# A change to a kernel

A Trainium2 kernel in Tile. Each change is traced through the code before it is run; then its result is given, and at the end why.

## The inputs

From the reference program:

~~~python
D_MODEL = 1024
BATCH = 1
SEQ = 512
DEPTH = 2
CHUNK = 64
N_MIXERS = 2
HEAD_SIZE = 64
N_HEADS = D_MODEL // HEAD_SIZE
D_FF = 4 * D_MODEL
CONV_WIDTH = 3
D_DECAY_LORA = 64
D_AAA_LORA = 64
D_MV_LORA = 32
D_GATE_LORA = 160
N_CONV_LAYERS = (DEPTH + 1) // 2
N_RWKV_LAYERS = DEPTH // 2
N_VRES = max(N_RWKV_LAYERS - 1, 0)
N_MOD = 6
NORM_EPS = 1e-6
GN_EPS = 64e-5
kernel_name = "hybrid_shortconv_rwkv7_adaln_encoder"
_drawn_inputs = setup_inputs
def setup_inputs(seed: int = 0) -> dict:
    key = jax.random.key(seed)
    ks = iter(jax.random.split(key, 40))
    D = D_MODEL
    nrm = lambda shape, s: jax.random.normal(next(ks), shape, jnp.float32) * s
    uni = lambda shape, lo, hi: jax.random.uniform(next(ks), shape, jnp.float32, lo, hi)
    NC, NR, NV = N_CONV_LAYERS, N_RWKV_LAYERS, N_VRES
    return {
        "x": nrm((BATCH, SEQ, D), 1.0),
        "c": nrm((BATCH, D), 1.0),
        "norm_g": 1.0 + nrm((DEPTH, 2, D), 0.05),
        "final_g": 1.0 + nrm((D,), 0.05),
        "ada_w": nrm((DEPTH, D, N_MOD * D), 0.5 * D ** -0.5),
        "ada_b": nrm((DEPTH, N_MOD * D), 0.02),
        "conv_w_in": nrm((NC, D, 3 * D), D ** -0.5),
        "conv_w": nrm((NC, CONV_WIDTH, D), CONV_WIDTH ** -0.5),
        "conv_w_out": nrm((NC, D, D), D ** -0.5),
        "rw_mu": uni((NR, 6, D), 0.0, 1.0),
        "rw_w_rkv": nrm((NR, 3, D, D), D ** -0.5),
        "rw_w_o": nrm((NR, D, D), D ** -0.5),
        "rw_w0": uni((NR, D), -6.5, -1.5),
        "rw_w1": nrm((NR, D, D_DECAY_LORA), D ** -0.5),
        "rw_w2": nrm((NR, D_DECAY_LORA, D), 0.1 * D_DECAY_LORA ** -0.5),
        "rw_a0": nrm((NR, D), 0.1),
        "rw_a1": nrm((NR, D, D_AAA_LORA), D ** -0.5),
        "rw_a2": nrm((NR, D_AAA_LORA, D), 0.1 * D_AAA_LORA ** -0.5),
        "rw_g1": nrm((NR, D, D_GATE_LORA), D ** -0.5),
        "rw_g2": nrm((NR, D_GATE_LORA, D), D_GATE_LORA ** -0.5),
        "rw_k_k": 0.85 + nrm((NR, D), 0.05),
        "rw_k_a": 1.0 + nrm((NR, D), 0.05),
        "rw_r_k": nrm((NR, N_HEADS, HEAD_SIZE), 0.1),
        "rw_ln_w": 1.0 + nrm((NR, D), 0.05),
        "rw_ln_b": nrm((NR, D), 0.02),
        "rw_v0": 1.0 + nrm((NV, D), 0.1),
        "rw_v1": nrm((NV, D, D_MV_LORA), D ** -0.5),
        "rw_v2": nrm((NV, D_MV_LORA, D), 0.1 * D_MV_LORA ** -0.5),
        "mlp_w1": nrm((DEPTH, D, D_FF), D ** -0.5),
        "mlp_w2": nrm((DEPTH, D_FF, D), D_FF ** -0.5),
    }
def setup_inputs(seed=0):
    import zlib
    import numpy as np
    out = dict(_drawn_inputs(seed))
    spreads = {}
    factors = {'rw_w1': 8.0,
     'rw_w2': 8.0,
     'rw_a0': 8.0,
     'rw_a1': 8.0,
     'rw_a2': 8.0,
     'rw_k_k': 3.521,
     'rw_k_a': 3.091,
     'rw_ln_w': 8.0,
     'rw_ln_b': 29.266}
    for name, (base, spread) in spreads.items():
        noise = np.random.default_rng([zlib.crc32(name.encode()), seed]).standard_normal(out[name].shape)
        drawn = base * np.exp(spread * noise) if base else spread * noise
        out[name] = __import__('jax').numpy.asarray(drawn.astype(out[name].dtype))
    for name, factor in factors.items():
        out[name] = (out[name] * factor).astype(out[name].dtype)
    return out
~~~

## The kernel

This version passes the check below. Parts that the changes do not touch are left out, as marked.

~~~python
import math
from contextlib import ExitStack
from itertools import islice
import concourse.bass as bass
import concourse.tile as tile
from concourse import mybir
from concourse.masks import make_identity
from concourse._compat import with_exitstack
F32 = mybir.dt.float32
F32R = mybir.dt.float32r
AF = mybir.ActivationFunctionType
ALU = mybir.AluOpType
PSUM = bass.MemoryType.PSUM
DRAM = bass.MemoryType.DRAM
P = 128
D = 1024
T = 512
KB = D // P
NFF = 4
C0 = math.exp(-0.5)
NBIG, NTMP, NRAW, NCV = 34, 9, 2, 3
NPRE, NLAST, NFIRST, KCHAIN = 7, 3, 3, 2
NWARM = 3
MANUAL = {mybir.EngineType.PE}
RORDER = (4, 5, 6, 7, 0, 1, 2, 3)
MSTEP, SIDE = (6.75, 6.5, 5.75, 2.75), (1.5, 1.0, 2.6, 2.2)
FILLS = 1.463, 1.0
POSTW = 0.742
STATY = 0.155
BENG = None
PLAN = "TfffffnWWsKlWsfcWKscfWscKWscfnWscsUWcscLLXcBLLXXLLXXLLXXaGAX"
# ... lines 32 to 37 stand in the diff
GLD = 0
ORDERS = ('a b2 b v k l w z y i I4 I w c d', 'i a4 b3 a3 v2 a3 a v3 k I v b3 w1 b c1 l2 w e l3 y l z d2 d c', 'a1 i a6 o9 a2 a b1 o2 k I1 o b2 I b w1 v w z1 l e z2 c1 z y d c', 'i a2 o9 a4 o1 o1 a I1 k I1 I1 o1 w3 o v1 I3 I w1 w c1 b1 b2 v3 v y3 b c6 z5 y z3 c2 l3 l d z3 z e c', 'o')
NORM_EPS = 1e-6
GN_EPS = 64e-5
VEC = {n: i for i, n in enumerate(
    ["ng00", "ng01", "ng10", "ng11", "fg"]
    + [f"ab{l}{v}" for l in range(2) for v in range(6)]
    + ["cw0", "cw1", "cw2"] + [f"mu{i}" for i in range(6)]
    + ["w0", "a0", "kk", "ka", "rk", "lnw", "lnb"])}
NVEC = len(VEC)
@with_exitstack
def trunk(ctx: ExitStack, tc: tile.TileContext, x_in, vec_in, c_in, ada0, ada, cin_a, wmain,
          l1_in, g1_in, l2_in, g2_in, out, stop=None):
    nc = tc.nc
    V, A, G, PE = nc.vector, nc.scalar, nc.gpsimd, nc.tensor
    ENGS = dict(A=None, V=V, G=G)
    const = ctx.enter_context(tc.tile_pool(name="const", bufs=1))
    ps = ctx.enter_context(tc.tile_pool(name="ps", bufs=8, space=PSUM))
    dram = ctx.enter_context(tc.tile_pool(name="dram", bufs=1, space=DRAM))
# ... lines 57 to 61 left out
    def bank(shape=(P, T)):
        return ps.tile(list(shape), F32, tag="ps", name=f"ps{uid()}")
    def sm(shape, bufs=2):
        return const.tile(list(shape), F32, tag="s" + "_".join(map(str, shape)), name=f"sm{uid()}", bufs=bufs)
    def big(shape=(P, 2, T), dt=F32R):
# ... lines 67 to 69 left out
    def tmp(dt=F32):
        return pool.tile([P, T], dt, tag="t", name=f"t{uid()}", bufs=NTMP)
    def pair():
        t = big()
        return t[:, 0], t[:, 1]
    def blocks():
        t = [big(dt=F32) for _ in range(KB // 2)]
        return [t[k // 2][:, k % 2] for k in range(KB)]
    x = blocks()
    vec = const.tile([P, NVEC * KB], F32, name="vec")
    cj = pool.tile([P, 2, D], F32, tag="x2", name="cj", bufs=1)
    cb, junk = cj[:, 0], cj[:, 1]
    cr, cs = (big((P, D), F32) for _ in range(2))
    nc.sync.dma_start(cr, c_in.broadcast_to([P, D]))
    nc.sync.dma_start(vec, vec_in)
    for k in range(KB):
        nc.sync.dma_start(x[k], x_in[:, k * T:(k + 1) * T])
    def vv(n, k=None):
        o = VEC[n] * KB
        return vec[:, o:o + KB] if k is None else vec[:, o + k:o + k + 1]
    ident = const.tile([P, P], F32, name="ident")
    make_identity(nc, ident)
    ones = const.tile([P, P], F32, name="ones")
    G.memset(ones, 1.0)
    cmask = const.tile([P, T], F32, name="cmask")
    G.memset(cmask, 1.0)
    G.memset(cmask.rearrange("p (c t) -> p c t", t=64)[:, :, 0:1], 0.0)
    epsn = const.tile([P, 1], F32, name="epsn")
    G.memset(epsn, NORM_EPS)
    epsg = const.tile([P, 1], F32, name="epsg")
    G.memset(epsg, GN_EPS)
# ... lines 101 to 103 left out
    wst = dict(raw={}, cv={}, nraw=0, ncv=0, pos=0, behind=None)
    NW = wmain.shape[0]
    def split(dst_hi, dst_lo, src, eng=None):
        A.copy(dst_hi, src)
        return (eng or V).tensor_tensor(dst_lo, src, dst_hi.bitcast(F32), op=ALU.subtract)
    def raw(src, shape=(P, KB, P)):
        t = pool.tile(list(shape), F32, tag="raw", name=f"raw{uid()}", bufs=NRAW)
        ins = nc.sync.dma_start(t, src)
        if wst["behind"] is not None:
            behind(ins, wst["behind"])
        return t
    def w_raw(upto):
        while wst["nraw"] < min(upto, NW):
            i = wst["nraw"]
            wst["raw"][i] = raw(wmain[i].rearrange("p (k m) -> p k m", m=P))
            wst["nraw"] += 1
    def w_conv(upto, spare=False, eng=None):
        while wst["ncv"] < min(upto, NW):
            i = wst["ncv"]
            w_raw(i + 1)
            hi, lo = ((big if spare else wtile)((P, KB, P)) for _ in range(2))
            wst["last"] = split(hi, lo, wst["raw"].pop(i), G if spare else eng)
            wst["cv"][i] = (hi, lo)
            wst["ncv"] += 1
    def w_take(n):
        i = wst["pos"]
        wst["pos"] += n
        w_conv(i + n)
        return [wst["cv"].pop(i + q) for q in range(n)]
    def w_ahead():
        w_conv(wst["pos"] + NCV - 1)
        w_raw(wst["pos"] + NCV - 1 + NRAW - 1)
    FULL = slice(0, T)
    HALVES = [slice(0, T // 2), slice(T // 2, T)]
    def passes(dst, whi, wlo, ahi, alo, start, stop):
        PE.matmul(dst, whi, ahi, start=start, stop=False)
        PE.matmul(dst, whi, alo, start=False, stop=False)
        return PE.matmul(dst, wlo, ahi, start=False, stop=stop)
    def linear(n, acts, norm=None, more=0, each=lambda k, sl: None):
        ws = w_take(n)
        pt = [bank() for _ in range(n + more)]
        for sl in HALVES if norm else (FULL,):
            if more and sl.start:
                w_conv(wst["pos"] + more, eng=G)
                ws += w_take(more)
            for k in range(KB):
                if norm and sl.start:
                    norm.block(k, sl)
                each(k, sl)
                hi, lo = acts[k]
                for i in range(n):
                    passes(pt[i][:, sl], ws[i][0][:, k, :], ws[i][1][:, k, :], hi[:, sl], lo[:, sl],
                           k == 0, k == KB - 1)
                for i in range(n, len(ws)):
                    passes(pt[i], ws[i][0][:, k, :], ws[i][1][:, k, :], hi, lo, k == 0, k == KB - 1)
                if norm and sl.start == 0 and k == KCHAIN:
                    norm.chain(HALVES[1])
        w_ahead()
        return pt
    mods = {(l, v): const.tile([P, KB], F32, name=f"mod{l}{v}") for l in range(2) for v in range(6)}
    ada_units = [(l, v, m) for l in range(2) for v in ((2, 3, 4, 5) if l == 0 else range(6)) for m in range(KB)]
    ast = dict(raw={}, n=0, d=0)
    def ada_dot(l, v, m, w):
        return V.tensor_tensor_reduce(junk, w, cb, 1.0, vv(f"ab{l}{v}", m), ALU.mult, ALU.add, mods[l, v][:, m:m + 1])
    def ada_pump(n):
        for _ in range(n):
            if ast["n"] >= len(ada_units):
                return
            while ast["d"] < min(len(ada_units), ast["n"] + 2):
# ... lines 173 to 181 left out
    add = [None]
    def add_sq(acc, k, sl):
        if k == 0:
            A.activation(acc[:, sl], x[k][:, sl], AF.Square)
        else:
            w = sl.stop - sl.start
            t = tmp()
            A.activation(t[:, :w], x[k][:, sl], AF.Square)
            add[0] = V.tensor_tensor(acc[:, sl], acc[:, sl], t[:, :w], op=ALU.add)
    def new_acc():
        return tmp()
    def rstd_bcast(acc, sl):
        n = (sl.stop - sl.start) // P
        pt = bank((P, n))
        for i in range(n):
            o = sl.start + i * P
            PE.matmul(pt[:, i:i + 1], acc[:, o:o + P], ones[:, 0:1], start=True, stop=True)
        sd = sm((P, 4))
        A.activation(sd[:, :n], pt, AF.Sqrt, scale=1.0 / D, bias=epsn)
        V.reciprocal(sd[:, :n], sd[:, :n])
        dg = tmp().rearrange("p (n m) -> p n m", m=P)
        V.tensor_tensor(dg[:, :n, :], ident.unsqueeze(1).broadcast_to([P, n, P]),
                        sd[:, :n].unsqueeze(2).broadcast_to([P, n, P]), op=ALU.mult)
        pb = bank((P, n * P))
        PE.matmul(pb, ones, dg[:, :n, :], start=True, stop=True)
        return pb
    def h_block(k, sl, pb, g, sh, hi, lo=None):
        w = sl.stop - sl.start
        t = tmp()
        V.scalar_tensor_tensor(t[:, :w], x[k][:, sl], g[:, k:k + 1], pb, op0=ALU.mult, op1=ALU.mult)
        A.activation(hi[:, sl], t[:, :w], AF.Identity, bias=sh[:, k:k + 1])
        return lambda: V.scalar_tensor_tensor(lo[:, sl], t[:, :w], sh[:, k:k + 1], hi[:, sl].bitcast(F32),
                                              op0=ALU.add, op1=ALU.subtract)
    class Norm:
        def __init__(self, l, s, acc, split_h=True):
            self.l, self.s, self.acc, self.split_h, self.h, self.pb = l, s, acc, split_h, None, {}
        def chain(self, sl):
            l, s = self.l, self.s
            if self.h is None:
                self.g = const.tile([P, KB], F32, name=f"gs{l}{s}")
                V.scalar_tensor_tensor(self.g, mods[l, 3 * s + 1], 1.0, vv(f"ng{l}{s}"), op0=ALU.add, op1=ALU.mult)
                self.h = [pair() for _ in range(KB)] if self.split_h else blocks()
            self.pb[sl.start] = rstd_bcast(self.acc, sl)
        def start(self, k, sl):
            hl = self.h[k] if self.split_h else (self.h[k],)
            return h_block(k, sl, self.pb[sl.start], self.g, mods[self.l, 3 * self.s], *hl)
        def block(self, k, sl):
            rest = self.start(0, sl) if k == 0 else self.rest
            if k + 1 < KB:
                self.rest = self.start(k + 1, sl)
            rest()
    class FinalNorm:
        def __init__(self, acc):
            self.acc = acc
        def chain(self, sl):
            self.pb = rstd_bcast(self.acc, sl)
        def block(self, k, sl):
            w = sl.stop - sl.start
            t = tmp()
            V.scalar_tensor_tensor(t[:, :w], x[k][:, sl], vv("fg", k), self.pb, op0=ALU.mult, op1=ALU.mult)
            nc.sync.dma_start(out[:, k * T + sl.start:k * T + sl.stop], t[:, :w])
    def dump():
        for k in range(KB):
            nc.sync.dma_start(out[:, k * T:(k + 1) * T], x[k])
    def residual(pt, m, sl, gt):
        V.scalar_tensor_tensor(x[m][:, sl], pt[:, sl], gt[:, m:m + 1], x[m][:, sl], op0=ALU.mult, op1=ALU.add)
    def out_linear(acts, gt, nxt, side=lambda: None):
        n = NLAST
        for m in range(KB - n):
            pt = linear(1, acts)[0]
            residual(pt, m, FULL, gt)
            add_sq(nxt.acc, m, FULL)
            side()
        ws = w_take(n)
        def mm(pt, i, sl):
            for k in range(KB):
                passes(pt[:, sl], ws[i][0][:, k, :], ws[i][1][:, k, :], acts[k][0][:, sl], acts[k][1][:, sl],
                       k == 0, k == KB - 1)
        last_tiles(mm, gt, nxt)
    def last_tiles(mm, gt, nxt, spare=NFIRST):
        n = NLAST
        pt = [bank() for _ in range(n)]
        for sl in HALVES:
            for i in range(n):
                mm(pt[i], i, sl)
                if sl.start == 0 and i < spare:
                    w_conv(wst["pos"] + i + 1, True)
                residual(pt[i], KB - n + i, sl, gt)
                add_sq(nxt.acc, KB - n + i, sl)
                if sl.start:
                    for k in range(KB * i // n, KB * (i + 1) // n):
                        nxt.block(k, HALVES[0])
# ... lines 274 to 286 stand in the diff
                    hid.append(pair())
                    split(*hid[-1], r)
                    side()
            if q < NFF - 1:
                for m in range(KB):
                    residual(linear(1, hid)[0], m, FULL, gt)
                    side()
            else:
                nxt = mknext(new_acc())
                out_linear(hid, gt, nxt, side)
        return nxt
    warm = bank()
    def keep_warm(n, after=None):
        for _ in range(n):
            m = PE.matmul(warm, ones, cmask, start=True, stop=True)
            if after is not None:
                behind(m, after)
    arw = {}
    def ada_load(k):
        arw[k] = [big((P, D), F32) for _ in range(2)]
        for i in (1, 0):
            first = nc.sync.dma_start(arw[k][i], ada0[k, i])
        return first
    def weights(k):
# ... lines 311 to 313 left out
        A.copy(w[0], wr)
        return w, lambda: V.tensor_tensor(w[1], wr, w[0].bitcast(F32), op=ALU.subtract)
    g0 = const.tile([P, KB], F32, name="gs00")
    ada_load(0)
    with tc.manual_schedule(engines={mybir.EngineType.PE, mybir.EngineType.DVE, mybir.EngineType.Activation}):
        A.activation(cs, cr, AF.Sigmoid)
        V.tensor_tensor(cb, cr, cs, op=ALU.mult)
        keep_warm(NWARM)
        acc = new_acc()
        for k in range(KB):
            add_sq(acc, k, FULL)
            if k in (3, 5):
                keep_warm(2, add[0])
        A.activation(sm((P, 1)), epsn, AF.Sqrt)
        pm = bank((P, 4))
        for b in range(4):
            PE.matmul(pm[:, b:b + 1], acc[:, b * P:(b + 1) * P], ones[:, 0:1], start=True, stop=True)
        ada_dot(0, 1, 0, arw[0][1])
        keep_warm(1)
        sd = sm((P, 4))
        A.activation(sd, pm, AF.Sqrt, scale=1.0 / D, bias=epsn)
        V.reciprocal(sd, sd)
        pb = bank()
        dg = tmp()
        for b in range(4):
            c = slice(b * P, (b + 1) * P)
            V.tensor_scalar(dg[:, c], ident, sd[:, b:b + 1], None, op0=ALU.mult)
            PE.matmul(pb[:, c], ones, dg[:, c], start=True, stop=True)
# ... lines 342 to 344 left out
        pts = [bank() for _ in range(NPRE)]
        for k in range(KB):
            ada_dot(0, 0, k, arw[k][0])
            V.scalar_tensor_tensor(g0[:, k:k + 1], mods[0, 1][:, k:k + 1], 1.0, vv("ng00", k), op0=ALU.add,
                                   op1=ALU.mult)
            h.append(pair())
            lo = h_block(k, FULL, pb, g0, mods[0, 0], *h[k])
# ... lines 352 to 354 left out
            if k + 1 < KB:
                first = ada_load(k + 1)
                ada_dot(0, 1, k + 1, arw[k + 1][1])
            lo()
# ... lines 359 to 361 left out
            for a, b in ((whi, 0), (wlo, 0), (whi, 1)):
                for i in range(NPRE):
                    PE.matmul(pts[i], a[:, i * P:(i + 1) * P], h[k][b], start=k == 0 and a is whi and not b,
                              stop=k == KB - 1 and b == 1)
    wst["behind"] = first
    w_ahead()
    wst["behind"] = None
    ada_pump(1)
    ob = []
    for j in range(KB):
        pc, pv, pg = [pts[3 * j + i] if 3 * j + i < NPRE else linear(1, h)[0] for i in range(3)]
        cs = tmp()
        A.copy(cs, pc)
        u = tmp()
        V.tensor_tensor(u, cs, pv, op=ALU.mult)
        t = tmp()
        A.activation(t, u, AF.Identity, scale=vv("cw2", j))
        V.scalar_tensor_tensor(t[:, 1:], u[:, :T - 1], vv("cw1", j), t[:, 1:], op0=ALU.mult, op1=ALU.add)
        V.scalar_tensor_tensor(t[:, 2:], u[:, :T - 2], vv("cw0", j), t[:, 2:], op0=ALU.mult, op1=ALU.add)
        V.tensor_tensor(t, t, pg, op=ALU.mult)
        ob.append(pair())
        split(*ob[j], t)
        ada_pump(3)
    ada_until(0, 4)
    n01 = Norm(0, 1, new_acc())
    out_linear(ob, mods[0, 2], n01)
    if stop == "conv":
        return dump()
    blk = const.tile([P, P], F32, name="blk")
    G.memset(blk, 0.0)
    G.memset(blk[0:64, 0:64], 1.0)
    G.memset(blk[64:, 64:], 1.0)
    blkr = const.tile([P, P], F32R, name="blkr")
    V.tensor_copy(blkr, blk)
    sum2 = const.tile([64, 96], F32, name="sum2")
    for r in range(0, 64, 32):
        V.tensor_copy(sum2[r:r + 32].rearrange("p (m c) -> p m c", c=32),
                      ident[r:r + 32, r:r + 32].unsqueeze(1).broadcast_to([32, 3, 32]))
    cen = const.tile([P, P], F32, name="cen")
    V.scalar_tensor_tensor(cen, blk, -1.0 / 64, ident, op0=ALU.mult, op1=ALU.add)
    mk = const.tile([P, 2, P], F32, name="mk")
    G.memset(mk, 1.0)
    for i, op in ((0, ALU.is_gt), (1, ALU.is_ge)):
        G.affine_select(out=mk[:, i], in_=mk[:, i], pattern=[[1, P]], compare_op=op, fill=0.0, base=0,
                        channel_multiplier=-1)
    mask = const.tile([P, 2, 64], F32, name="mask")
    V.tensor_copy(mask[0:64], mk[0:64, :, 0:64])
    V.tensor_copy(mask[64:], mk[64:, :, 64:])
    omu = const.tile([P, 6, KB], F32, name="omu")
    V.tensor_scalar(omu.rearrange("p n k -> p (n k)"), vec[:, VEC["mu0"] * KB:(VEC["mu5"] + 1) * KB], -1.0, 1.0,
                    op0=ALU.mult, op1=ALU.add)
    half1 = const.tile([P, 1], F32, name="half1")
    G.memset(half1, 0.5)
    half = const.tile([P, 4, KB], F32, name="half")
    hka, oka, hw0, ha0 = (half[:, i] for i in range(4))
    for dst, n, f, o in ((hka, "ka", 0.5, 0.0), (oka, "ka", -0.5, 1.0), (hw0, "w0", 0.5, 0.0), (ha0, "a0", 0.5, 0.0)):
        V.tensor_scalar(dst, vv(n), f, o, op0=ALU.mult, op1=ALU.add)
    h = []
    def mix(n, k, sl, hi=None, lo=None, eng=None, split_now=True, eng_u=None):
        w = sl.stop - sl.start
        o = int(sl.start == 0)
        t = tmp()
        if eng_u is not None:
            eng_u.tensor_scalar(t[:, :w], h[k][:, sl], omu[:, n, k:k + 1], 0.0, op0=ALU.mult, op1=ALU.add)
        else:
            A.activation(t[:, :w], h[k][:, sl], AF.Identity, scale=omu[:, n, k:k + 1])
        def rest():
            V.scalar_tensor_tensor(t[:, o:w], h[k][:, sl.start + o - 1:sl.stop - 1], vv(f"mu{n}", k), t[:, o:w],
                                   op0=ALU.mult, op1=ALU.add)
            if hi is None:
                return t
            split(hi[:, sl], lo[:, sl], t[:, :w], eng)
        return rest() if split_now else rest
    class Mixed(Norm):
        def __init__(self, acc):
            super().__init__(1, 0, acc, split_h=False)
            self.xk = []
        def start(self, k, sl):
            if not self.xk:
                h[:] = self.h
                self.xk.extend(pair() for _ in range(KB))
            super().start(k, sl)
            return mix(2, k, sl, *self.xk[k], eng=G, split_now=False, eng_u=(V, None)[k % 2])
# ... lines 445 to 450 left out
    def by_row(dst, src, f, w):
        G.tensor_tensor(dst, src, f.unsqueeze(2).broadcast_to([P, KB, w]), op=ALU.mult)
# ... lines 453 to 476 left out
    def second_split(n):
        hi, lo = big((P, D)), big((P, D))
# ... lines 479 to 492 left out
    NCH = T // 64
# ... lines 494 to 505 left out
        (V.tensor_copy if KEYC[j] == "V" else A.copy)(kb[j][:, 0], pt)
        sq = ar[j][:, 0] if j in ar else kb[j][:, 1]
        A.activation(sq, pt, AF.Square, scale=vv("kk", j))
# ... lines 509 to 521 left out
    def inv_norms(j0, j1, after=None):
# ... lines 523 to 535 left out
    def beside(k, sl):
        mixed_products(lora, lw["wa0"][:, k], lw["wa1"][:, k], sl, k == 0, k == KB - 1, k)
    pts = linear(NFIRST, n10.xk, n10, NMORE, beside)
    for pt in pts:
        key(pt)
    gs = dram.tile([P, KB, T], F32, name="gs")
    sp = dram.tile([KB // 2, 2, P, 2 * T], F32, name="sp")
    with tc.manual_schedule(engines=MANUAL):
# ... lines 544 to 587 left out
        def scaled():
# ... lines 589 to 603 left out
            pb = bank()
# ... lines 605 to 618 left out
        def chunk_back(lag):
# ... lines 620 to 622 left out
            if not Xs:
                Xs.append(pool.tile([P, 2, 32, 32], F32, tag="x2", name="xs2", bufs=1))
# ... lines 625 to 751 left out
        He, Arb, BK, SV, pY, TI, Z = {}, {}, {}, {}, {}, {}, {}
        ob = [None] * KB
        def held(ins):
            behind(ins, gate[0])
# ... lines 756 to 775 left out
        vt, bo, vdone, xv = {}, {}, set(), []
        def v_tile(j):
            w_conv(wst["pos"] + 1)
            (whi, wlo), = w_take(1)
            pt = bank()
            for k in range(KB):
                passes(pt, whi[:, k, :], wlo[:, k, :], *xv[k], k == 0, k == KB - 1)
                yield 0.65
            w_ahead()
            if j % 2 == 0:
                t = big(dt=F32)
                vt[j], vt[j + 1] = t[:, 0], t[:, 1]
            held(A.copy(vt[j], pt))
            vdone.add(j)
        def values(g, p):
            j = 2 * g + p
            while j not in vdone:
                c = next(side)
                assert c >= 0
                yield c
            turned(j, 2, vt[j])
            yield 0.9
        def bonus(g, p):
            j = 2 * g + p
            pbn = bank()
            hi, lo = tmp(F32R), tmp(F32R)
            split(hi, lo, bo.pop(j), BENG)
            PE.matmul(pbn, blkr, hi, start=True, stop=False)
            PE.matmul(pbn, blkr, lo, start=False, stop=True)
            V.tensor_tensor(vt[j], vt[j], pbn, op=ALU.mult)
            yield 0.86
        def turned_blocks(g):
            t2 = TI[g] = big((P, 16, 64), F32)
            held(V.transpose(t2.rearrange("p u t -> p (u t)"), TT[g].rearrange("p u t -> p (u t)")))
            for o in (0, 64):
                G.memset(t2[o:o + 32, :, 32:], 0.0)
            yield 0
        def inverse_level(g):
            t2 = TI[g]
            pw = bank((P, 16, 32))
# ... lines 816 to 818 left out
            W1 = tmp().rearrange("p (u t) -> p u t", t=32)
            for o in (0, 64):
                A.copy(W1[o + 32:o + 64], pw[o + 32:o + 64])
            yield 1.0
            pt = bank((P, 16, 32))
# ... lines 824 to 826 left out
            for o in (0, 64):
                A.copy(t2[o + 32:o + 64, :, 0:32], pt[o + 32:o + 64])
            yield 1.0
        def corrected(g, p):
            z = Z.pop((g, p))
            if p == 0:
                Arb[g] = big((P, 2, NCH, 64), F32)
            for q in range(2):
                pz = bank((P, 4, 2, 64))
                cs = slice(4 * q, 4 * q + 4)
                for c in range(4):
# ... lines 838 to 840 left out
                    if c % 2:
                        yield 0.5
                for hh in range(2):
                    A.copy(BK[g, hh][rows_of(hh), p, cs], pz[rows_of(hh), :, 0])
                A.copy(Arb[g][:, p, cs], pz[:, :, 1])
        def turned(j, n, src):
            g, p = j // 2, j % 2
            pt = bank((P, 4, P))
# ... lines 849 to 853 left out
            for hh in range(2):
# ... lines 855 to 857 left out
                for par in range(2):
                    src = pt[rows_of(par), :, 64 * hh:64 * hh + 64]
                    held(A.copy(dst[:, :, par], src) if (hh ^ par) in TA[n] else V.tensor_copy(dst[:, :, par], src))
        def prestage(g, p):
# ... lines 862 to 864 left out
            bo[j] = tmp()
            V.scalar_tensor_tensor(bo[j], rt, vv("rk", j), kt, op0=ALU.mult, op1=ALU.mult)
            prb = bank((P, NCH, 64))
            for c in range(NCH):
# ... lines 869 to 871 left out
                if c % 4 == 3:
                    yield 0.85
            held(V.tensor_tensor(Z[g, p][:, :, 1], prb, mask[:, 1].unsqueeze(1).broadcast_to([P, NCH, 64]),
                                 op=ALU.mult))
            for q in range(2):
                pk = bank((P, 4, 2, 64))
                for c in range(4):
# ... lines 879 to 882 left out
                    if c % 2:
                        yield 0.67
                for hh in range(2):
                    o = rows_of(hh, True)
                    dst = H[hh][o].rearrange("p n (c t) -> p n c t", t=64)[:, :, 4 * q:4 * q + 4]
                    V.tensor_tensor(dst, pk[o].rearrange("p c n t -> p n c t"),
                                    mask[o].unsqueeze(2).broadcast_to([64, 2, 4, 64]), op=ALU.mult)
            kbv = kb[j].rearrange("p n (c t) -> p n c t", t=64)
            G.tensor_tensor(kbv, kbv, eend[g][:, p].unsqueeze(1).unsqueeze(3).broadcast_to([P, 2, NCH, 64]),
                            op=ALU.mult)
        def columns(g, p):
            j = 2 * g + p
            for n in range(2):
                turned(j, n, kb[j][:, 1 - n])
                yield 0.6
        outs_late, last_wc = [], [None]
        def step(g, c, ready):
            js = (2 * g, 2 * g + 1)
            H = lambda p, hh: He[js[p]] if hh == 0 else ar[js[p]]
            if c == 0:
                for p in range(2):
                    pY[js[p]] = bank()
            UV = pool.tile([P, 2, 2, 64], F32, tag="uv", name=f"uv{uid()}", bufs=3)
            for hh in range(2):
                o = rows_of(hh, True)
                A.copy(UV[o, hh], SV[g, hh][o, :, c])
            pt = bank((P, 2, 2, 64))
# ... lines 910 to 913 left out
            A.copy(UV[64:, 1], pt[64:, 0])
            if c == 0:
                gate[0] = wc
            for hh in range(2):
                if 0 < c < NCH - 1:
                    r = rows_of(hh)
                    G.tensor_tensor(SV[g, hh][r, :, c + 1], SV[g, hh][r, :, c],
                                    eend[g][r, :, c:c + 1].broadcast_to([64, 2, 64]), op=ALU.mult)
# ... lines 922 to 924 left out
            if outs_late:
                outs_late.pop(0)()
            yield
            if c < NCH - 1:
                for p in range(2):
                    for hh in range(2):
                        PE.matmul(pt[rows_of(hh), 1, p], BK[g, hh][:, p, c], UV[:, hh, p], start=True, stop=True)
                for hh in range(2):
                    r = rows_of(hh)
                    if c:
                        V.tensor_tensor(SV[g, hh][r, :, c + 1], SV[g, hh][r, :, c + 1], pt[r, 1], op=ALU.add)
                    else:
                        V.tensor_copy(SV[g, hh][r, :, c + 1], pt[r, 1])
            def outputs():
                for p in range(2):
                    for hh in range(2):
                        r = rows_of(hh)
                        PE.matmul(pY[js[p]][r, cuts[c]], SV[g, hh][:, p, c], H(p, hh)[:, 1, cuts[c]], start=True,
                                  stop=False)
                for p in range(2):
                    for hh in range(2):
                        r = rows_of(hh)
                        PE.matmul(pY[js[p]][r, cuts[c]], UV[r, hh, p], Arb[g][r, p, c], start=False, stop=True)
            outs_late.append(outputs)
# ... lines 949 to 1012 stand in the diff
        def weave(*gens):
            gens = list(gens)
            while gens:
                for gn in list(gens):
                    c = next(gn, None)
                    if c is None:
                        gens.remove(gn)
                    else:
                        yield c
        def order(g):
            parts = {"i": turned_blocks(g), "I": inverse_level(g)} if g < NG else {}
            if g > 1:
                parts["o"] = post(g - 2)
            for p in range(2 if g < NG else 0):
                parts["ab"[p]] = prestage(g, p)
                parts["vw"[p]] = values(g, p)
                parts["kl"[p]] = columns(g, p)
                parts["cd"[p]] = corrected(g, p)
                parts["yz"[p]] = bonus(g, p)
            def loads():
                if 2 <= g + 1 < NG:
                    gate[0] = last_wc[0]
                    even(g + 1)
                yield 0
            parts["e"] = loads()
            for e in ORDERS[g].split():
                if e[0] in parts:
                    yield from (islice(parts[e[0]], int(e[1:])) if e[1:] else parts[e[0]])
                elif e[0] == "w":
                    yield 0.6
        class Fill:
            def __init__(self, *gens):
                self.gens, self.left = list(gens), [0.0] * len(gens)
            def __call__(self, *budgets):
                for i, b in enumerate(budgets):
                    self.left[i] += b
                while True:
                    i = max(range(len(budgets)), key=lambda i: self.left[i] if self.gens[i] else -1e9)
                    if self.left[i] <= 0 or self.gens[i] is None:
                        return
                    c = next(self.gens[i], None)
                    if c is None:
                        self.gens[i] = None
                    elif c < 0:
                        self.left[i] = min(self.left[i], 0.0)
                    else:
                        self.left[i] -= c
        NG = KB // 2
        def x_back():
            xy = pool.tile([P, 2, 2, T], F32, tag="x2", name="xy", bufs=1)
            t = [xy[:, 0], xy[:, 1], big(dt=F32), big(dt=F32)]
            x[:] = [t[k // 2][:, k % 2] for k in range(KB)]
            for k in range(KB):
                held(nc.sync.dma_start(x[k], xs[:, k]))
            yield XWAIT
        nr, sub0 = KB - done["R"], subst[0]
        def beside_tile(i, mixes):
            while len(xv) < mixes:
                xv.append(pair())
                mix(3, len(xv) - 1, FULL, *xv[-1])
            if steps:
# ... lines 1074 to 1080 stand in the diff
                spill()
            gates()
            if j < 2:
                He[j] = big(dt=F32)
                nc.sync.dma_start(He[j][0:64], ar[j][0:64])
            beside_tile(i, KB * (i + 1) // nr)
        inverted()
        for i in range(NVEARLY):
            while len(vdone) <= i:
                next(side)
            beside_tile(nr + i, KB)
        assert not steps
        begin(0)
        Fill(order(0))(1e9)
        fill = Fill(None, side)
# ... lines 1096 to 1117 stand in the diff
    if stop == "mlp1":
        return dump()
_INS = ["x", "vec", "c", "ada0", "ada", "cin_a", "wmain", "l1", "g1", "l2", "g2"]
def _layout(inp):
    import numpy as np
    f = lambda n: np.asarray(inp[n])
    d = {}
    d["x"] = f("x")[0].T.reshape(KB, P, T).transpose(1, 0, 2).reshape(P, KB * T)
    d["c"] = f("c")
    vs = {"ng00": f("norm_g")[0, 0], "ng01": f("norm_g")[0, 1], "ng10": f("norm_g")[1, 0],
          "ng11": f("norm_g")[1, 1], "fg": f("final_g"),
          "w0": f("rw_w0")[0], "a0": f("rw_a0")[0], "kk": f("rw_k_k")[0], "ka": f("rw_k_a")[0],
          "rk": f("rw_r_k")[0].reshape(-1), "lnw": f("rw_ln_w")[0], "lnb": f("rw_ln_b")[0]}
    for l in range(2):
        for v in range(6):
            vs[f"ab{l}{v}"] = f("ada_b")[l, v * D:(v + 1) * D]
    for i in range(3):
        vs[f"cw{i}"] = f("conv_w")[0, i]
    for i in range(6):
        vs[f"mu{i}"] = f("rw_mu")[0, i]
    d["vec"] = np.concatenate([vs[n].reshape(KB, P).T for n in VEC], axis=1)
# ... lines 1139 to 1148 left out
    tiles = order[NPRE:]
    tiles += list(cols(f("conv_w_out")[0]))
    def mlp(l):
        up = cols(f("mlp_w1")[l])
        r = []
        for q in range(NFF):
            r += list(up[q * KB:(q + 1) * KB])
            r += list(cols(f("mlp_w2")[l, q * D:(q + 1) * D]))
        return r
    tiles += mlp(0)
    for i in (1, 0, 2):
        w = cols(f("rw_w_rkv")[0, i])
        tiles += [w[j] for j in (RORDER if i == 0 else range(KB))]
    tiles += list(f("rw_w_o")[0].reshape(KB, P, D))
    tiles += mlp(1)
    d["wmain"] = np.stack(tiles)
# ... lines 1165 to 1171 left out
def kernel(**inputs):
# ... lines 1173 to 1177 left out
    for n, a in _layout(inputs).items():
        arrays[f"in_{n}"] = a
        args.append(nc.dram_tensor(f"in_{n}", a.shape, mybir.dt.from_np(a.dtype), kind="ExternalInput").ap())
    args.append(nc.dram_tensor("out_0", (P, KB * T), F32, kind="ExternalOutput").ap())
# ... lines 1182 to 1185 left out
    return _np.ascontiguousarray(o.reshape(P, KB, T).transpose(2, 1, 0).reshape(1, T, D))
~~~

## The check

Each version is built for the chip and then run in the instruction-level simulator with its race detector on. The run must end, and the outputs must be finite and agree with the reference within bounds. A version can fail by a data race, a semaphore race, a deadlock, NaN or inf, wrong values, a read of memory that it has not written, or a refusal by the build. The simulator fills memory that was never written with NaN and refuses most reads of bytes that still belong to an earlier tile. Tile gives a tile its slot at its first write; tiles of one tag take their slots in the order in which the code first writes them, while other ready work may be reordered; a deadlock over slots is found when the kernel is built. The race detector takes semaphore waits and drains, with what follows from them, as order. Queue order serves between TensorE's matmuls and transposes, except in the row-tile case below; on another engine it does not order a compute instruction's write after an earlier compute instruction's read, whatever the distance. It also counts as data races, when nothing orders them, two engines on one PSUM bank and 32-partition quadrant, reads included; two matmuls from different row tiles of one tiling mode into one bank and quadrant; and two Pool instructions in which different Q7 cores both read or both write the same 16 partitions, the cores being counted from each operand's start partition. A wait on an engine's compute instruction covers its earlier compute instructions. Most reads of SBUF or PSUM bytes last written under another tensor's name are refused, padding included.

## Change 1, to the kernel above

~~~diff
--- before.py
+++ after.py
@@ -32,6 +32,7 @@
 NVEARLY, NSUB, USUB = 2, 7, 0.06
 G2ENG = None
 NMORE = 2
+NEARLY, NBESIDE = (3, 5), 3
 TA = (0, 1), (0, 1), (0, 1)
 XWAIT = 10.067
 KEYC = 'VAAAVAAA'
@@ -274,13 +275,13 @@
             if sl.start == 0:
                 w_ahead()
                 nxt.chain(sl)
-    def mlp(l, norm, mknext, side=lambda: None):
+    def mlp(l, norm, mknext, side=lambda: None, tiles=()):
         gt = mods[l, 5]
         for q in range(NFF):
             hid = []
             while len(hid) < KB:
                 first = q == 0 and not hid
-                for pt in linear(NFIRST if first else 1, norm.h, norm if first else None):
+                for pt in first and tiles or linear(NFIRST if first else 1, norm.h, norm if first else None):
                     r = tmp()
                     A.activation(r, pt, AF.Relu)
                     V.tensor_tensor(r, r, r, op=ALU.mult)
@@ -949,64 +950,98 @@
             if c == NCH - 1:
                 outs_late.pop(0)()
             yield
-        def post(g):
-            pv = bank((P, 4, 2, 2))
-            sqs, gts = [], []
+        normed, stepped, gts_of = set(), set(), {}
+        def post(g, sl=FULL):
+            while sl.stop < T and (g, sl.stop) not in stepped:
+                yield -1
+            first, w = sl.start == 0, sl.stop - sl.start
+            nb = w // P
+            pv = bank((P, nb, 2, 2))
+            sqs = []
+            if first:
+                gts_of[g] = [tmp() for _ in range(2)]
+                for p in range(2):
+                    held(nc.sync.dma_start(gts_of[g][p], gs[:, 2 * g + p]))
+            gts = gts_of[g]
             for p in range(2):
-                gts.append(tmp())
-                held(nc.sync.dma_start(gts[p], gs[:, 2 * g + p]))
                 sqs.append(tmp())
-                A.activation(sqs[p], pY[2 * g + p], AF.Square, scale=0.125)
+                A.activation(sqs[p][:, :w], pY[2 * g + p][:, sl], AF.Square, scale=0.125)
             for p in range(2):
                 j = 2 * g + p
                 yw = tmp()
-                A.activation(yw, pY[j], AF.Identity, scale=vv("lnw", j))
-                V.scalar_tensor_tensor(vt[j], vt[j], vv("lnb", j), gts[p], op0=ALU.add, op1=ALU.mult)
-                G.tensor_tensor(gts[p], gts[p], yw, op=ALU.mult)
+                A.activation(yw[:, :w], pY[j][:, sl], AF.Identity, scale=vv("lnw", j))
+                if first:
+                    V.scalar_tensor_tensor(vt[j], vt[j], vv("lnb", j), gts[p], op0=ALU.add, op1=ALU.mult)
+                G.tensor_tensor(gts[p][:, sl], gts[p][:, sl], yw[:, :w], op=ALU.mult)
             yield 0
             for p in range(2):
-                for b in range(4):
+                for b in range(nb):
                     PE.matmul(pv[:, b, p], sqs[p][:, b * P:(b + 1) * P], blk[:, 0:P:64], start=True, stop=True)
                     yield STATY
-            sd = const.tile([P, 2, 4, 2], F32, name=f"sd{g}")
+            sd = const.tile([P, 2, 4, 2], F32, name=f"sd{g}{sl.start}")
             for p in range(2):
-                A.activation(sd[:, p], pv[:, :, p], AF.Sqrt, bias=epsg)
-                V.reciprocal(sd[:, p], sd[:, p])
-                A.copy(sqs[p].rearrange("p (b h m) -> p b h m", b=4, h=2),
-                       sd[:, p].unsqueeze(3).broadcast_to([P, 4, 2, 64]))
-            yield POSTW
+                A.activation(sd[:, p, :nb], pv[:, :, p], AF.Sqrt, bias=epsg)
+                V.reciprocal(sd[:, p, :nb], sd[:, p, :nb])
+                A.copy(sqs[p][:, :w].rearrange("p (b h m) -> p b h m", b=nb, h=2),
+                       sd[:, p, :nb].unsqueeze(3).broadcast_to([P, nb, 2, 64]))
+            yield POSTW * nb / 4
             for p in range(2):
                 j = 2 * g + p
                 pb = bank()
-                for b in range(4):
+                for b in range(nb):
                     PE.transpose(out=pb[:, b * P:(b + 1) * P], in_=sqs[p][:, b * P:(b + 1) * P], identity=ident)
-                V.tensor_tensor(gts[p], gts[p], pb, op=ALU.mult)
-                V.tensor_tensor(gts[p], gts[p], vt[j], op=ALU.add)
-                ob[j] = pair()
-                split(*ob[j], gts[p])
-                yield 0.6
+                V.tensor_tensor(gts[p][:, sl], gts[p][:, sl], pb[:, :w], op=ALU.mult)
+                V.tensor_tensor(gts[p][:, sl], gts[p][:, sl], vt[j][:, sl], op=ALU.add)
+                if first:
+                    ob[j] = pair()
+                split(ob[j][0][:, sl], ob[j][1][:, sl], gts[p][:, sl])
+                normed.add((j, sl.stop))
+                yield 0.6 * nb / 4
         WENG = None, None, G
-        def o_part(g, nxt=None):
-            while ob[2 * g + 1] is None:
+        def o_product(ws, g, pt, m, sl):
+            for i in range(2):
+                hi, lo = ob[2 * g + i]
+                passes(pt[:, sl], ws[i][0][:, m], ws[i][1][:, m], hi[:, sl], lo[:, sl], i == 0, i == 1)
+        def o_part(g):
+            while (2 * g + 1, T) not in normed:
                 yield -1
             ws = w_take(2)
-            gt = mods[1, 2]
-            def mm(pt, m, sl):
-                for i in range(2):
-                    hi, lo = ob[2 * g + i]
-                    passes(pt[:, sl], ws[i][0][:, m], ws[i][1][:, m], hi[:, sl], lo[:, sl], i == 0, i == 1)
-            fin = nxt is not None
-            for m in range(KB - NLAST * fin):
+            for m in range(KB):
                 pt = bank()
-                mm(pt, m, FULL)
-                residual(pt, m, FULL, gt)
-                if fin:
-                    add_sq(nxt.acc, m, FULL)
+                o_product(ws, g, pt, m, FULL)
+                residual(pt, m, FULL, mods[1, 2])
                 yield 1.3
-            if fin:
-                last_tiles(lambda pt, i, sl: mm(pt, KB - NLAST + i, sl), gt, nxt)
-            else:
-                w_conv(wst["pos"] + 2, eng=WENG[g])
+            w_conv(wst["pos"] + 2, eng=WENG[g])
+        n11, wlast, wfirst, early = Norm(1, 1, new_acc()), [], [], []
+        def o_half(sl, beside=None):
+            while (2 * NG - 1, sl.stop) not in normed:
+                yield -1
+            if not wlast:
+                wlast.extend(w_take(2))
+                w_conv(wst["pos"] + NEARLY[0], True)
+            for m in range(KB):
+                pt = bank()
+                o_product(wlast, NG - 1, pt, m, sl)
+                residual(pt, m, sl, mods[1, 2])
+                add_sq(n11.acc, m, sl)
+                yield 0.75
+                if beside is not None:
+                    next(beside, None)
+        def mlp_half(n, sl, blocks):
+            while len(early) < n[1]:
+                early.append(bank())
+                wfirst.extend(w_take(1))
+            for k in range(KB):
+                if blocks:
+                    n11.block(k, sl)
+                hi, lo = n11.h[k]
+                for i in range(*n):
+                    passes(early[i][:, sl], wfirst[i][0][:, k, :], wfirst[i][1][:, k, :], hi[:, sl], lo[:, sl],
+                           k == 0, k == KB - 1)
+                yield 0.36 * (n[1] - n[0])
+        def chained(sl):
+            n11.chain(sl)
+            yield 0.5
         def chain(*gens):
             for gn in gens:
                 yield from gn
@@ -1074,7 +1109,8 @@
                 advance(sub0 + (1 - sub0) * (i + 1) / NSUB)
                 if not steps:
                     nc.sync.dma_start(sc2.rearrange("q p s t -> p q s t"), Xs[0])
-        side = chain(*(v_tile(j) for j in range(KB)), x_back(), o_part(0), o_part(1), o_part(2))
+        side = chain(*(v_tile(j) for j in range(KB)), x_back(), o_part(0), o_part(1), o_part(2),
+                     o_half(HALVES[0]), chained(HALVES[0]), mlp_half((0, NEARLY[0]), HALVES[0], True))
         for i in range(nr):
             j = r_tile()
             while done["p"] < min(done["R"], KB // 2):
@@ -1096,22 +1132,33 @@
         for g in range(NG):
             cost = 16.6 * (g + 1 < NG) + (3.0 + POSTW) * (g > 0)
             fill.gens[0], fill.left[0] = order(g + 1), 0.0
+            if g + 1 == NG:
+                fill.gens[0] = chain(fill.gens[0], post(g, HALVES[0]))
             def ready():
                 if g + 1 < NG:
                     begin(g + 1)
             f, r = cost / MSTEP[g] / 2.5, SIDE[g] / 2.5
             for c in range(NCH):
                 for i, b in enumerate(step(g, c, ready)):
+                    if c == NCH // 2 and not outs_late:
+                        stepped.add((g, T // 2))
                     b = FILLS[i]
                     fill(f * b, r * b)
             fill(1e9, 0.0)
-        Fill(post(NG - 1), side)(1e9, 1e9)
-    n11 = Norm(1, 1, new_acc())
-    for _ in o_part(NG - 1, n11):
-        pass
+        Fill(post(NG - 1, HALVES[1]), side)(1e9, 1e9)
+        w_ahead()
+        late_tiles = mlp_half((NEARLY[0], NEARLY[1]), HALVES[0], False)
+        for _ in o_half(HALVES[1], islice(late_tiles, NBESIDE)):
+            pass
+        n11.chain(HALVES[1])
+        for _ in late_tiles:
+            pass
+        for _ in mlp_half((0, NEARLY[1]), HALVES[1], True):
+            pass
+        w_ahead()
     if stop == "rwkv":
         return dump()
-    fin = mlp(1, n11, lambda acc: FinalNorm(acc))
+    fin = mlp(1, n11, lambda acc: FinalNorm(acc), tiles=early)
     fin.chain(HALVES[1])
     for k in range(KB):
         fin.block(k, HALVES[1])
~~~

### Trace

**Step 1. The diff, hunk by hunk.**
- Constants: `NEARLY, NBESIDE = (3, 5), 3`.
- `mlp`: a new parameter `tiles`; the first group of PSUM banks may come from it instead of from `linear`.
- `post(g, sl)`: works on a column range; touches `pY` banks, `pv`, `pb`, tag "t" tiles, `vt`, `ob`, and new names `sd{g}{start}`; fills `normed`.
- `o_part` loses its `nxt` arm. `o_half`, `mlp_half` and `chained` are new; they touch `wlast`, `wfirst`, five `early` banks, `n11.acc`, `n11.h`, "big" slots and converted weight slots.
- `side` gains `o_half`, `chained` and `mlp_half` on the first half.
- Main loop: `stepped` is filled at c = 4, `post(3, HALVES[0])` is chained after `order(4)`, and the tail now stands inside the manual schedule for TensorE.

**Step 2. `mlp`.** `first and tiles or linear(...)`: for l = 0 `tiles` is `()`, so `linear` runs as before. For l = 1 `early` holds five banks, then `linear(1, ...)` runs three times, giving eight `hid` pairs. The weights taken are M0..M4 through `wfirst`, then M5..M7, in `wmain` order. No index slips.

**Step 3. Is the first half of `pY` complete when `post(3, HALVES[0])` reads it?** In `step` for c = 4, `outs_late.pop(0)()` emits the outputs of chunk 3 before the first yield. At i = 0 the list is empty, so `stepped.add((3, 256))` happens with chunks 0..3 emitted. The guard `while sl.stop < T and (g, sl.stop) not in stepped: yield -1` holds until then.

TensorE later writes columns 256.. of the same bank while ScalarE reads columns 0..255. Both go through one tile, and Tile serializes same-bank accesses of two engines within a tensor, so no collision results. A later `start=True` clears bits, not data, as the Trainium skill's PSUM page states, and the first half is no longer accumulating.

**Step 4. Values in the halved `post`.** On the first half `vt[j] = (vt + lnb) * gts` runs over all 512 columns, before `G.tensor_tensor(gts[p][:, sl], ...)` changes columns 0..255. On the second half, columns 256..511 of `gts` still hold the loaded gate. `sd30` and `sd3256` are distinct names, and `sd[:, p, :nb]` with nb = 2 is written before it is read. `pb[:, :w]` reads only the two transposed blocks. `ob[j]` is made once and filled in both halves; `normed` gates (7, 256) and (7, 512). GpSimd operands are all in SBUF.

**Step 5. PSUM banks.** With `early` at 3, `n11.pb[0]` 1, `pY` 2 and `step`'s `pt` 1, seven are live. In the last `post`, `pv` makes seven, and the `pY` reads precede the `pb` writes. The tail has five `early`, one or two for `pt`, then the chain's two. Eight suffice in code order.

**Step 6. Tag "t" with 9 slots.** Held across halves are two `gts` and `n11.acc`; add two `sqs`, one or two `yw` and two `h_block` tiles. The most is nine, and they drain in code order. "big" gains six for the spare weights and eight for `n11.h`, while `ob[0..5]` and the earlier groups are gone after `o_part(2)`. No shortage is shown.

**Step 7. Converted weight slots.** Which tiles are live in the `wtile` kind? `o_part(2)` ends with `w_conv(wst["pos"] + 2, eng=WENG[g])`, `spare` False, so the last two `rw_w_o` tiles, W6 and W7, are converted into `wtile` slots: hi and lo each, four tiles.

`o_half(HALVES[0])` takes them into `wlast`, then `w_conv(wst["pos"] + NEARLY[0], True)` puts M0, M1, M2 into `big`. `mlp_half((0, 3), ...)` takes those three, so the position stands at M3 when `side` ends. `Fill(...)(1e9, 1e9)` runs `side` to its end.

Then `w_ahead()` calls `w_conv(wst["pos"] + NCV - 1)`, position plus 2: M3 and M4 are converted, without `spare`. That asks for four more `wtile` tiles while `wlast` is still to be read by `o_half(HALVES[1])`. Four pairs, eight tiles, are wanted at once.

**Step 8. How many `wtile` slots are there?** The line that defines `wtile` is left out. `NCV = 3` names the count, and the printed uses fit three pairs: `linear(1)` takes one and `w_ahead` keeps two more; `out_linear` takes three, and `last_tiles` converts three into `big` precisely while those three are held.

Space speaks too. `big` 34 × 4 KiB = 139264 bytes; "t" 9 × 2 KiB = 18432; "raw" 2 × 4 KiB = 8192; "x2" 8192; "uv" 3 × 1 KiB = 3072; six `wtile` 24576. The sum is 201728. Usable space per partition is about 208 KiB by the Trainium skill's SBUF page, leaving about 11,100. Printed constants (`vec` 4 × 264 = 1056, `cmask` 2048, `mk` 1024, and `ident`, `ones`, `blk`, `blkr`, `cen`, `mask` at 512 each) already take 7200. Two further 4 KiB slots, 8192, do not fit; one further slot would not hold M4's lo.

**Step 9. Does the shortage only delay, or close a cycle?** M3 takes the third pair. M4's first write waits for a W6 or W7 slot, hence for every reader of those tiles. Each m of `o_half(HALVES[1])` reads all four through `o_product(wlast, ...)`, so the release follows m = 7.

TensorE is in manual order. After m = 0, `next(beside, None)` starts `late_tiles`: `mlp_half((3, 5), ...)` takes M3 and M4, and at k = 0 `for i in range(*n)` issues passes with `wfirst[3]`, then `wfirst[4]`, which is M4. Those stand before m = 1..7 of `o_half` on the queue.

So M4's matmul waits for M4's conversion, the conversion for the slot, and the slot for TensorE's m = 7, which stands behind M4's matmul. Trips m = 1 and m = 2 repeat the pattern; m = 7 is never reached. No reordering on ScalarE or GpSimd opens this, because TensorE's order is fixed.

**Step 10. Remaining places.** `n11.block` writes `n11.h` per half before `passes` reads it. `late_tiles` with `blocks` False reads first-half columns already written. The `w_ahead()` that closes the tail comes after all its readers.

**Step 11. Weighing.** Races, values and unwritten reads close in steps 3 to 6. The slot cycle of step 9 holds on every schedule if `wtile` has three pairs, which `NCV` and the space sum both indicate. The forecast is a deadlock over the converted-weight slots, found at build. The doubt left is the unseen `wtile` line.

Verdict before the run: it deadlocks (chance of passing: 13 in 100).

### Result

The version deadlocked.

~~~text
DeadlockException: Deadlock detected!
Tile w1364_8815 (needed by I-8817, InstTensorCopy from kernel.py::108) is waiting for a slot of tag 'w' of pool 'pool' (bufs=6); all of that tag's slots are held by w1308_8566, w1309_8567, w1311_8572, w1312_8573, w1361_8809, w1362_8810.
Tile raw1398_9123 (needed by I-9124, InstDMACopy from kernel.py::112) is waiting for a slot of tag 'raw' of pool 'pool' (bufs=2); all of that tag's slots are held by raw1363_8813, raw1366_8819.
If the tiles on a line above must be live at the same time, raise bufs= for their tag or give some of them another tag.
  line 1229, in kernel: with tile.TileContext(nc) as tc:
~~~

## Trying a fix

Steps 7 to 9 found it: tag 'w', bufs=6, is full with w1308 to w1312 (likely W6 and W7) and w1361, w1362 (M3); w1364, M4's, waits. The raw line follows from that. M3 and M4 need slots outside 'w', as M0 to M2 have.

~~~diff
--- before.py
+++ after.py
@@ -1147,4 +1147,5 @@
             fill(1e9, 0.0)
         Fill(post(NG - 1, HALVES[1]), side)(1e9, 1e9)
+        w_conv(wst["pos"] + NEARLY[1] - NEARLY[0], True)
         w_ahead()
         late_tiles = mlp_half((NEARLY[0], NEARLY[1]), HALVES[0], False)
~~~

M3 and M4 now take four `big` tiles, so 'w' holds only W6 and W7 until the closing `w_ahead()`, whose readers are all past. `w_ahead()` then only loads one raw tile. `big` in the tail: `x` 2, `ob` 2, `vt` 1, `n11.h` 8, M0 to M4 10, in all 23 of 34. The message shows no wait on another tag; a hidden race or a value fault in the new halves is the remaining risk, and it weighs little. Chance of passing: 82 in 100.

The patched version passed the check.

The patched version passed the check and was not run on a chip. The patch cures the fault and keeps the whole change; it gives up four more `big` slots and moves the subtraction for M3 and M4 from VectorE to GpSimd. "no wait on another tag" is false: the message shows one on 'raw' too, which the cause itself names. The 23 of 34 rests partly on the left-out definition of `big`.

## Why change 1 failed

The rule comes from the message and the code: a slot's release must not stand, in a fixed engine order, behind a reader of the tile that waits for that slot. With the patch, M4's first write no longer waits for a 'w' slot, so this cycle is gone. Before the change, `o_part` took the last `rw_w_o` pair and `last_tiles` converted into `big`, with no MLP pass among the products.

On a chip. The build stops while the instructions are being ordered, so no program exists and nothing reaches a chip.

The trace in hindsight. The forecast was right. Step 9 decided it, following the conversion, the slot and the TensorE order through the m = 0 trip; steps 7 and 8 supplied the count.

Step 8 rested on the left-out `wtile` line, inferring three pairs from `NCV` and the space sum; `bufs=6` confirms it. Recounted, its sums hold: 201728 bytes, about 11,100 left, 7200 taken by constants.

The trace did not forecast the message's second line, on tag 'raw'. It follows from the same cycle, since one of the two `raw` slots is held for M4's conversion.

Steps 5 and 6 judged the `ps`, "t" and `big` slots partly from left-out lines; the patched version builds and passes with those uses, and with four more `big` tiles for M3 and M4.

To carry over. When a change keeps weight tiles alive longer and interleaves another consumer on an engine whose order is fixed, count the slots of each tag at every conversion, and check that the readers that free a slot are not issued behind a reader of the tile that waits for it.
